# A change to a kernel

A Trainium2 kernel in Tile. Each change is traced through the code before it is run; then its result is given, and at the end why.

## The inputs

From the reference program:

~~~python
D_MODEL = 2048
BATCH = 1
SEQ = 512
DEPTH = 1
N_META = 16
EPS = 1e-6
MLA_HEADS = 16
Q_LORA = 512
KV_LORA = 512
QK_NOPE = 128
QK_ROPE = 64
V_HEAD = 128
ROPE_THETA = 10000.0
Q_BLOCK = 128
SSM_WIDTH = 1024
SSM_GROUP = 16
SSM_GROUPS = SSM_WIDTH // SSM_GROUP
SSM_STATE = 64
DT_MIN = 1e-3
DT_MAX = 1e-1
N_BRANCH = 2
D_FF = -(-8 * D_MODEL // (3 * 256)) * 256
OFF_Q = Q_LORA
OFF_KV = OFF_Q + KV_LORA
OFF_KR = OFF_KV + QK_ROPE
OFF_U = OFF_KR + SSM_WIDTH
IN_WIDTH = OFF_U + N_BRANCH * D_MODEL
kernel_name = "hybrid_mla_s5_gated_block"
~~~

## The kernel

This version passes the check below. Parts that the changes do not touch are left out, as marked.

~~~python
from contextlib import ExitStack
import numpy as np
import concourse.bacc as _bacc
import concourse.bass as bass
import concourse.tile as tile
from concourse import mybir
from concourse.bass_utils import run_bass_kernel_spmd
F32 = mybir.dt.float32
R = mybir.dt.float32r
BF = mybir.dt.bfloat16
I32 = mybir.dt.int32
AF = mybir.ActivationFunctionType
ALU = mybir.AluOpType
AX = mybir.AxisListType
P = 128
D = 2048
KT = 16
META = 16
SEQ = 512
T = META + SEQ
HT = T // 2
HEADS = 16
NFT = 44
NCH = 11
EPS = 1e-6
SCALE = (128 + 64) ** -0.5
NEG = -1.0e30
CL = 8
NC_ = T // CL
BP = 8
BG = 16
def _cols(w):
    k, m = w.shape
    nt, nb = m // P, k // 1024
    a = w.reshape(nb, 8, P, nt, P).transpose(3, 0, 2, 1, 4)
    return a.reshape(nt * nb, P, 1024)
def _prep(i):
    f = lambda n: np.asarray(i[n])
    x = f("x")[0]
    w_in = f("w_in")[0]
    h = np.concatenate([f("meta_tokens"), x], axis=0)
    xT = np.ascontiguousarray(h.T).reshape(KT, P, T)
    wq = f("w_q_up")[0].reshape(512, HEADS, 192)
    wkv = f("w_kv_up")[0].reshape(512, HEADS, 256)
    kt4 = lambda w: w.reshape(4, P, -1).transpose(1, 0, 2).reshape(P, -1)
    kr = w_in[:, 1024:1088]
    x1, x2 = kr[:, :32], kr[:, 32:]
    blocks = [
        _cols(w_in[:, 1088:2112]),
        _cols(w_in[:, 512:1024]),
        _cols(np.concatenate([x1, x2, x2, x1], axis=1)),
        _cols(w_in[:, 0:512]),
        _cols(w_in[:, 2112:6208]),
    ]
    for hd in range(HEADS):
        if hd % 4 == 0:
            a = wq[:, hd:hd + 4, 128:160].reshape(512, P)
            b = wq[:, hd:hd + 4, 160:192].reshape(512, P)
            blocks.append(np.concatenate([kt4(a), kt4(b)], axis=1)[None])
        blocks.append(np.concatenate([kt4(wkv[:, hd, :128]), kt4(wq[:, hd, :128])], axis=1)[None])
        if hd % 2 == 0:
            blocks.append(kt4(wkv[:, hd:hd + 2, 128:].reshape(512, 256))[None])
    blocks.append(_cols(f("w_attn_proj")[0]))
    gl = np.stack([_cols(f("w_glu_val")[0]), _cols(f("w_glu_gate")[0])], axis=1)
    blocks.append(gl.reshape(32, P, 1024))
    blocks.append(_cols(f("w_out")[0]))
    g = _cols(f("w_ffn_gate")[0]).reshape(NFT, 2, P, 1024)
    u = _cols(f("w_ffn_up")[0]).reshape(NFT, 2, P, 1024)
    gu = np.concatenate([g, u], axis=1)
    dn = f("w_ffn_down")[0].reshape(NCH, 4, P, 8, 2, P).transpose(0, 3, 2, 4, 1, 5).reshape(NCH, 8, P, 1024)
# ... lines 71 to 80 left out
    st = lambda v: v.reshape(32, 2, 64).transpose(1, 2, 0).reshape(P, 32)
# ... lines 82 to 85 left out
    def ct(v):
        c = v.transpose(0, 2, 1).reshape(32, 2, 64, 16).transpose(1, 2, 0, 3)
        o = np.zeros((2, 64, 32, 48), v.dtype)
        o[..., :16] = c
        o[0, :, :, 16:32] = c[0]
        o[1, :, :, 32:48] = c[1]
        return o.reshape(P, 32, 48)
# ... lines 93 to 97 left out
    half = 32
# ... lines 99 to 101 left out
    cs = np.stack([np.tile(cos, (4, 1)), np.tile(sin, (4, 1))], axis=1)
    kcs = np.concatenate([cos, cos, -sin, sin], axis=0)
# ... lines 104 to 109 left out
class Stream:
    RAW, HL, AHEAD = 3, 3, 2
    def __init__(self, nc, pool, ap):
        self.nc, self.pool, self.ap, self.n = nc, pool, ap, ap.shape[0]
        self.raw, self.hl = {}, {}
        self.nd = self.ns = self.cur = 0
    def load(self, upto):
        while self.nd < min(upto, self.n):
            b = self.nd
            t = self.pool.tile([P, 1024], F32, tag="wraw", name=f"wraw{b}", bufs=self.RAW)
            self.nc.sync.dma_start(t, self.ap[b])
            self.raw[b] = t
            self.nd += 1
    def split(self, upto):
        while self.ns < min(upto, self.n):
            b = self.ns
            self.load(b + 1)
            w = self.raw.pop(b)
            hi = self.pool.tile([P, 1024], R, tag="whi", name=f"whi{b}", bufs=self.HL)
            lo = self.pool.tile([P, 1024], R, tag="wlo", name=f"wlo{b}", bufs=self.HL)
            self.nc.scalar.activation(hi, w, AF.Copy)
            self.nc.vector.tensor_tensor(lo, w, hi, op=ALU.subtract)
            self.hl[b] = (hi, lo)
            self.ns += 1
    def use(self):
        b = self.cur
        self.cur += 1
        self.split(b + 1 + self.AHEAD)
        self.load(b + 1 + self.AHEAD + self.RAW)
        return self.hl.pop(b)
def build(tc, A, out):
    nc = tc.nc
    ctx = ExitStack()
    with ctx:
        sp = ctx.enter_context(tc.tile_pool(name="sp", bufs=1))
        pp = ctx.enter_context(tc.tile_pool(name="pp", bufs=1, space=bass.MemoryType.PSUM))
        dp = ctx.enter_context(tc.tile_pool(name="dp", bufs=1, space=bass.MemoryType.DRAM))
        ctx.enter_context(tc.manual_schedule())
        _emit(nc, sp, pp, dp, A, out)
def _emit(nc, sp, pp, dp, A, out):
    PE, ACT, DVE, POOL = nc.tensor, nc.scalar, nc.vector, nc.gpsimd
    cnt = [0]
    def sb(shape, dt, tag, bufs=1):
        cnt[0] += 1
        return sp.tile(shape, dt, tag=tag, name=f"{tag}_{cnt[0]}", bufs=bufs)
    BANKS = {"A": 2, "B": 2, "D": 1, "Q": 1, "V": 1}
    def ps(shape, tag):
        cnt[0] += 1
        return pp.tile(shape, F32, tag=tag, name=f"ps{tag}_{cnt[0]}", bufs=BANKS[tag])
    def ev(n=T, dt=F32):
        return sb([P, T], dt, "ev", bufs=3)[:, :n]
    def mm(o, l, r, start, stop):
        PE.matmul(o, lhsT=l, rhs=r, start=start, stop=stop)
    def hilo(hi, lo, src):
        ACT.activation(hi, src, AF.Copy)
        DVE.tensor_tensor(lo, src, hi, op=ALU.subtract)
    def tt(o, a, b, op, eng=DVE):
        eng.tensor_tensor(o, a, b, op=op)
    def stt(o, a, s, b, op0, op1):
        DVE.scalar_tensor_tensor(o, a, s, b, op0=op0, op1=op1)
    def ts(o, a, s1, s2, op0, op1=None):
        if op1 is None:
            DVE.tensor_scalar(o, a, s1, None, op0=op0)
        else:
            DVE.tensor_scalar(o, a, s1, s2, op0=op0, op1=op1)
    MUL, ADD, SUB = ALU.mult, ALU.add, ALU.subtract
    st = Stream(nc, sp, A["wst"])
    ud = dp.tile([1024, CL, NC_], F32, name="ud")
    yd = dp.tile([1024, CL, 64], F32, name="yd")
    kd = dp.tile([16, 64, CL, 16], F32, name="kd")
    sg = dp.tile([32, P, SEQ], F32, name="sg")
    gv = sb([P, 56], F32, "gv")
    nc.sync.dma_start(gv, A["gains"])
    ones = sb([P, P], F32, "ones")
    POOL.memset(ones, 1.0)
    bg_gen = [None]
    def bg(n=1):
        for _ in range(n):
            if bg_gen[0] is None:
                return
            try:
                next(bg_gen[0])
            except StopIteration:
                bg_gen[0] = None
    def dense(X, nk, outs, after=None):
        for b0 in range(0, nk, 8):
            hi, lo = st.use()
            for k in range(8):
                kt = b0 + k
                wh, wl = hi[:, k * P:(k + 1) * P], lo[:, k * P:(k + 1) * P]
                xt = X[kt]
                for o, c0, c1 in outs:
                    mm(o, wh, xt[:, 0, c0:c1], kt == 0, False)
                for o, c0, c1 in outs:
                    mm(o, wh, xt[:, 1, c0:c1], False, False)
                for o, c0, c1 in outs:
                    mm(o, wl, xt[:, 0, c0:c1], False, kt == nk - 1)
            bg()
            if after is not None:
                after()
    def sumsq(acc, src, first, n):
        if first:
            ACT.activation(acc[:, :n], src, AF.Square)
        else:
            q = ev(n)
            ACT.activation(q, src, AF.Square)
            tt(acc[:, :n], acc[:, :n], q, ADD, POOL)
    def rstd_of(acc, n, dim, dst, tags=("Q", "V")):
        cuts = [(0, n)] if n <= 512 else [(0, HT), (HT, T)]
        v = ev(n)
        for (a, b), tg in zip(cuts, tags):
            p = ps([P, 512], tg)
            mm(p[:, :b - a], ones, acc[:, a:b], True, True)
            ts(v[:, a:b], p[:, :b - a], 1.0 / dim, EPS, MUL, ADD)
        y = dst[:, :n]
        ACT.activation(y, v, AF.Abs_reciprocal_sqrt)
        tt(v, v, y, MUL)
        tt(v, v, y, MUL)
        ts(v, v, -0.5, 1.5, MUL, ADD)
        tt(y, y, v, MUL)
# ... lines 230 to 244 left out
    acc = sb([P, T], F32, "acc")
    rstd_x = sb([P, T], F32, "rstd")
    n = []
    for k in range(KT):
# ... lines 249 to 260 left out
        n.append(t)
    def evac_u(j, outs):
        u = ev()
        uv = u.rearrange("p (s c) -> p c s", s=CL)
        for o, c0, c1 in outs:
            r = rstd_x[:, c0:c1].rearrange("p (c s) -> p c s", s=CL)
            tt(uv[:, c0 // CL:c1 // CL], o.rearrange("p (c s) -> p c s", s=CL), r, MUL)
        POOL.dma_start(ud[j * P:(j + 1) * P].rearrange("f s c -> f (s c)"), u)
    def halves(tag0, tag1):
        return [(ps([P, 512], tag0)[:, :HT], 0, HT), (ps([P, 512], tag1)[:, :HT], HT, T)]
# ... lines 271 to 284 left out
    def cmul(o_re, o_im, a_re, a_im, b_re, b_im, t1, t2):
        tt(t1, a_re, b_re, MUL)
        tt(t2, a_im, b_im, MUL)
        tt(o_re, t1, t2, SUB)
        tt(t1, a_re, b_im, MUL)
        tt(t2, a_im, b_re, MUL)
        tt(o_im, t1, t2, ADD)
    MAGIC = 12582912.0
    def ssm():
        prm = sb([P, 3, 32], F32, "sprm")
        POOL.dma_start(prm, A["sprm"])
        lr, li, ls = prm[:, 0], prm[:, 1], prm[:, 2]
        w = sb([P, 16, 32], F32, "sw")
        wi = sb([P, 32], I32, "swi")
        yield
        def exp_(dst, x):
            xc, kf, r, e = w[:, 12], w[:, 13], w[:, 14], w[:, 15]
            ts(xc, x, 88.0, -87.0, ALU.min, ALU.max)
            ts(kf, xc, 1.4426950408889634, MAGIC, MUL, ADD)
            ts(kf, kf, -MAGIC, None, ADD)
            stt(r, kf, -0.693359375, xc, MUL, ADD)
            stt(r, kf, 2.12194440e-4, r, MUL, ADD)
            ts(e, r, 1.0 / 5040, None, MUL)
            for c in (1.0 / 720, 1.0 / 120, 1.0 / 24, 1.0 / 6, 0.5, 1.0):
                stt(e, e, c, r, ADD, MUL)
            ts(e, e, 1.0, None, ADD)
            ts(wi, kf, 127.0, 8388608.0, ADD, MUL)
            tt(e, e, wi.bitcast(F32), MUL)
            stt(dst, x, -87.0, e, ALU.is_ge, MUL)
        step, rr, th = w[:, 0], w[:, 1], w[:, 2:4]
        exp_(step, ls)
        yield
        tt(rr, lr, step, MUL)
        exp_(rr, rr)
        yield
        tt(w[:, 2], li, step, MUL)
        ts(w[:, 3], w[:, 2], 8.0, None, MUL)
        q, a, z = w[:, 4:6], w[:, 6:8], w[:, 8:10]
        sn, co, tA = w[:, 10:12], w[:, 12:14], w[:, 14:16]
        ts(q, th, 0.6366197723675814, MAGIC, MUL, ADD)
        ts(q, q, -MAGIC, None, ADD)
        stt(a, q, -1.5703125, th, MUL, ADD)
        stt(a, q, -4.837512969970703125e-4, a, MUL, ADD)
        stt(a, q, -7.54978995489188216e-8, a, MUL, ADD)
        ts(z, q, 0.25, MAGIC, MUL, ADD)
        ts(z, z, -MAGIC, None, ADD)
        stt(q, z, -4.0, q, MUL, ADD)
        tt(z, a, a, MUL)
        yield
        ts(sn, z, 1.0 / 362880, None, MUL)
        for c in (-1.0 / 5040, 1.0 / 120, -1.0 / 6):
            stt(sn, sn, c, z, ADD, MUL)
        stt(sn, sn, 1.0, a, ADD, MUL)
        ts(co, z, -1.0 / 3628800, None, MUL)
        for c in (1.0 / 40320, -1.0 / 720, 1.0 / 24, -0.5):
            stt(co, co, c, z, ADD, MUL)
        ts(co, co, 1.0, None, ADD)
        stt(tA, q, -1.0, q, MUL, ALU.max)
        ts(z, tA, -1.0, 1.0, MUL, ADD)
        ts(tA, tA, -1.0, 2.0, MUL, ADD)
        tt(q, q, tA, MUL)
        cs_, sn_ = w[:, 6:8], w[:, 2:4]
        yield
        tt(tA, sn, z, MUL)
        tt(sn_, co, q, MUL)
        tt(sn_, sn_, tA, ADD)
# ... lines 351 to 360 left out
        tt(pw[:, 1, :, 1], rr, sn_[:, 0], MUL)
        t1 = w[:, 8:12].rearrange("p a b -> p (a b)")
        t2 = w[:, 12:16].rearrange("p a b -> p (a b)")
        yield
        for m in (1, 2, 4):
            bc = lambda i: pw[:, i, :, m:m + 1].to_broadcast([P, 32, m])
            v1 = t1[:, :32 * m].rearrange("p (a b) -> p a b", b=m)
            v2 = t2[:, :32 * m].rearrange("p (a b) -> p a b", b=m)
            cmul(pw[:, 0, :, m + 1:2 * m + 1], pw[:, 1, :, m + 1:2 * m + 1],
                 pw[:, 0, :, 1:m + 1], pw[:, 1, :, 1:m + 1], bc(0), bc(1), v1, v2)
        tt(e8[:, 2], rr, rr, MUL)
        tt(e8[:, 2], e8[:, 2], e8[:, 2], MUL)
        tt(e8[:, 2], e8[:, 2], e8[:, 2], MUL)
        yield
        cf = sb([P, 2, 32], F32, "scf")
        nr, den, s1 = w[:, 8], w[:, 9], w[:, 10]
        ab_re, ab_im = pw[:, 0, :, 1], pw[:, 1, :, 1]
        ts(nr, ab_re, -1.0, None, ADD)
        tt(den, lr, lr, MUL)
        tt(s1, li, li, MUL)
# ... lines 381 to 387 left out
        tt(s1, nr, li, MUL)
        tt(cf[:, 1], cf[:, 1], s1, SUB)
        tt(cf[:, 1], cf[:, 1], den, MUL)
        yield
        for b in range(4):
            j0, g0 = b * BP, b * BG
            js = slice(j0, j0 + BP)
            Bt = sb([P, 2, BP, 16], F32, "sw")
            POOL.dma_start(Bt, A["sb"][:, :, js])
            Ct = sb([P, 2, BP, 48], F32, "sC")
            POOL.dma_start(Ct, A["sc"][:, :, js])
            Dg = sb([P, BG * 16], F32, "sK")
            POOL.dma_start(Dg, A["sd"][:, g0 * 16:(g0 + BG) * 16])
            U = sb([P, BG, NC_], F32, "U")
            for i in range(CL):
                POOL.dma_start(U[i * 16:(i + 1) * 16],
                               ud[g0 * 16:(g0 + BG) * 16, CL - 1 - i].rearrange("(g p) c -> p g c", p=16))
            yield
            T1 = sb([P, 2 * T], F32, "T1")
            T2 = sb([P, 2 * T], F32, "T2")
            cfb = lambda i: cf[:, i, js].unsqueeze(2).to_broadcast([P, BP, 48])
            c1 = T1[:, :BP * 48].rearrange("p (a b) -> p a b", b=48)
            c2 = T1[:, 512:512 + BP * 48].rearrange("p (a b) -> p a b", b=48)
            c3 = T2[:, :BP * 48].rearrange("p (a b) -> p a b", b=48)
            tt(c1, Ct[:, 0], cfb(0), MUL)
            tt(c2, Ct[:, 1], cfb(1), MUL)
            tt(c1, c1, c2, SUB)
            tt(c2, Ct[:, 0], cfb(1), MUL)
            tt(c3, Ct[:, 1], cfb(0), MUL)
            stt(Ct[:, 1], c2, -1.0, c3, MUL, SUB)
            DVE.tensor_copy(Ct[:, 0], c1)
            yield
            BL = sb([P, 2, BP, CL * 16], F32, "ssA")
            def expand(dst, src, k0, sign):
                pws = lambda i: pw[:, i, js, k0:k0 + CL].unsqueeze(3).to_broadcast([P, BP, CL, 16])
                sv = lambda i: src[:, i, :, 0:16].unsqueeze(2).to_broadcast([P, BP, CL, 16])
                d4 = lambda i: dst[:, i].rearrange("p j (s q) -> p j s q", q=16)
                f4 = lambda t: t[:, :BP * CL * 16].rearrange("p (j s q) -> p j s q", s=CL, q=16)
                a1, a2 = f4(T1), f4(T2)
                op_re, op_im = (SUB, ADD) if sign > 0 else (ADD, SUB)
                tt(a1, sv(0), pws(0), MUL)
                tt(a2, sv(1), pws(1), MUL)
                tt(d4(0), a1, a2, op_re)
                yield
                tt(a1, sv(1), pws(0), MUL)
                tt(a2, sv(0), pws(1), MUL)
                tt(d4(1), a1, a2, op_im)
                yield
            yield from expand(BL, Bt, 0, 1)
            yield
            pk = ps([P, 512], "Q")
            for j in range(BP):
                o = pk[:, j * 32:(j + 1) * 32]
                mm(o, BL[:, 0, j], Ct[:, 0, j, 16:48], True, False)
                mm(o, BL[:, 1, j], Ct[:, 1, j, 16:48], False, True)
            tt(Dg, pk[:, :BG * 16], Dg, ADD)
            for i in range(CL):
                POOL.dma_start(kd[:, g0:g0 + BG, i], Dg[i * 16:(i + 1) * 16].rearrange("p (g o) -> p g o", o=16))
            yield
            BT = sb([P, BP, 2, P], F32, "ssB")
            for j in range(0, BP, 2):
                pt = ps([P, 4, P], "B")
                for i in range(4):
                    PE.transpose(pt[:, i], BL[:, i % 2, j + i // 2], ident)
                ACT.activation(BT[:, j:j + 2].rearrange("p a b c -> p (a b) c"), pt, AF.Copy)
                yield
            ER = sb([P, 4, BP, NC_], F32, "ER")
            er, ei = ER[:, 0], ER[:, 2]
            POOL.memset(er[:, :, 0], 1.0)
            POOL.memset(ei[:, :, 0], 0.0)
            POOL.memset(ER[:, 3, :, 0], 0.0)
            DVE.tensor_copy(er[:, :, 1], e8[:, 0, js])
            DVE.tensor_copy(ei[:, :, 1], e8[:, 1, js])
            DVE.tensor_copy(ER[:, 3, :, 1:], e8[:, 2, js].unsqueeze(2).to_broadcast([P, BP, NC_ - 1]))
            m = 1
            while m + 1 < NC_:
                k = min(m, NC_ - 1 - m)
                v = lambda t: t[:, :BP * k].rearrange("p (a b) -> p a b", b=k)
                bc = lambda t: t[:, :, m:m + 1].to_broadcast([P, BP, k])
                cmul(er[:, :, m + 1:m + 1 + k], ei[:, :, m + 1:m + 1 + k], er[:, :, 1:1 + k], ei[:, :, 1:1 + k],
                     bc(er), bc(ei), v(T1), v(T2))
                m += k
                yield
            ts(ER[:, 1], ER[:, 2], -1.0, None, MUL)
            yield
            E3 = ER.rearrange("p a j c -> p a (j c)")
            V = sb([P, 2, T], F32, "v")
            W = sb([P, 2, T], F32, "w")
            m1 = T1.rearrange("p (a b) -> p a b", a=2)
            m2 = T2.rearrange("p (a b) -> p a b", a=2)
            for h in range(2):
                pS = ps([P, 2, 512], "D")
                for jl in range(4):
                    j = h * 4 + jl
                    for g2 in range(2):
                        for ri in range(2):
                            mm(pS[g2 * 64:(g2 + 1) * 64, ri, jl * NC_:(jl + 1) * NC_],
                               BT[:, j, ri, g2 * 64:(g2 + 1) * 64], U[:, 2 * j + g2], True, True)
                yield
                h0, h1 = h * HT, (h + 1) * HT
                S = pS[:, :, :HT]
                tt(m1[:, :, :HT], S, E3[:, 0:1, h0:h1].to_broadcast([P, 2, HT]), MUL)
                tt(m2[:, :, :HT], S[:, ::-1], E3[:, 2:0:-1, h0:h1], MUL)
                tt(V[:, :, h0:h1], m1[:, :, :HT], m2[:, :, :HT], ADD)
                yield
            for ri in range(2):
                DVE.tensor_tensor_scan(W[:, ri], E3[:, 3], V[:, ri], 0.0, op0=MUL, op1=ADD)
            yield
            tt(m1, W, E3[:, 0:1].to_broadcast([P, 2, T]), MUL)
            tt(m2, W[:, ::-1], E3[:, 1:3], MUL)
            yield
            tt(V, m1, m2, ADD)
            X4 = V.rearrange("p a (j c) -> p a j c", c=NC_)
            TT = sb([P, BG, P], F32, "ssB")
            POOL.memset(TT, 0.0)
            for i in range(CL):
                s = CL - 1 - i
                POOL.dma_start(TT[i * 16:(i + 1) * 16, :, s * 16:],
                               kd[:, g0:g0 + BG, 0:i + 1].rearrange("p g t o -> p g (t o)"))
            yield
            CLt = sb([P, 2, BP, P], F32, "ssA")
            yield from expand(CLt, Ct, 1, -1)
            yield
            Y = sb([P, BG, 64], F32, "T1")
            pys = [ps([P, BP, 64], "V"), ps([P, BP, 64], "Q")]
            for j in range(BP):
                for g2 in range(2):
                    r0, o = g2 * 64, pys[g2][:, j]
                    mm(o, TT[:, 2 * j + g2], U[:, 2 * j + g2, 2:66], True, False)
                    for ri in range(2):
                        mm(o, CLt[r0:r0 + 64, ri, j], X4[r0:r0 + 64, ri, j, 1:65], False, ri == 1)
                if j == 3:
                    yield
            for g2 in range(2):
                ACT.activation(Y[:, g2::2], pys[g2], AF.Copy)
            yield
            for t in range(CL):
                POOL.dma_start(yd[g0 * 16:(g0 + BG) * 16, t].rearrange("(g p) c -> p g c", p=16),
                               Y[t * 16:(t + 1) * 16])
            yield
    kvl = sb([P, 4, T], F32, "ssA")
    acc_kv = sb([P, T], F32, "acc")
    for j in range(4):
        o = halves("A", "B")
        dense(n, KT, o)
        for p, c0, c1 in o:
            tt(kvl[:, j, c0:c1], p, rstd_x[:, c0:c1], MUL)
        sumsq(acc_kv, kvl[:, j], j == 0, T)
    KS = sb([P, 2, T], R, "KS")
    o = halves("A", "B")
    dense(n, KT, o)
    kcs = ev()
    POOL.dma_start(kcs, A["kcs"])
    kr = ev()
    for p, c0, c1 in o:
        tt(kr[:, c0:c1], p, rstd_x[:, c0:c1], MUL)
    tt(kr, kr, kcs, MUL)
    krs = ev()
    POOL.dma_start(krs[0:64], kr[64:128])
    tt(kr[0:64], kr[0:64], krs[0:64], ADD)
    hilo(KS[0:64, 0], KS[0:64, 1], kr[0:64])
    POOL.dma_start(KS[64:128], KS[0:64])
    rs = ev()
    def normed(raw, acc_, nn, gcol, tag0):
        r = ev(nn)
        rstd_of(acc_, nn, 512, r)
        res = []
        for k in range(4):
            t = ev(nn)
            stt(t, raw[k], gv[:, gcol + k:gcol + k + 1], r, MUL, MUL)
            o_ = sb([P, 2, nn], R, f"H{tag0 + k}")
            hilo(o_[:, 0], o_[:, 1], t)
            res.append(o_)
        return res
    kvn = normed([kvl[:, k] for k in range(4)], acc_kv, T, 52, 4)
    q2 = [sb([P, 2, SEQ], F32, t) for t in ("v", "w")]
    ql = [q2[k // 2][:, k % 2] for k in range(4)]
    acc_q = sb([P, T], F32, "acc")
    bg_gen[0] = ssm()
    for j in range(4):
        p = ps([P, 512], "A")
        dense(n, KT, [(p, META, T)])
        tt(ql[j], p, rstd_x[:, META:], MUL)
        sumsq(acc_q, ql[j], j == 0, SEQ)
    qn = None
    for j in range(32):
        p = ps([P, 512], "A")
        dense(n, KT, [(p, META, T)], bg)
        if j == 0:
            qn = normed(ql, acc_q, SEQ, 48, 0)
        e = ev(SEQ)
        tt(e, p, rstd_x[:, META:], MUL)
        ACT.activation(e, e, AF.Sigmoid)
        POOL.dma_start(sg[j], e)
    bg(10 ** 6)
    raw = {}
    for tag, h0, c in (("ssA", 0, 4), ("ssB", 4, 4), ("T1", 8, 2), ("T2", 10, 2), ("v", 12, 2), ("w", 14, 2)):
        t = sb([P, c, SEQ], F32, tag)
        for i in range(c):
            raw[h0 + i] = t[:, i]
    cs = sb([P, 2, SEQ], F32, "sC")
    POOL.dma_start(cs, A["cs"][:, :, META:])
    QS = sb([P, 2, SEQ], R, "U")
    pt01 = sb([P, 2, 4, P], R, "S10")
    pt23a = sb([P, 2, 4, P], R, "S11")
    pt23b = sb([P, 2, 4, P], R, "S12")
    ptm = sb([16, 2, 4, P], R, "S13")
    POOL.memset(pt01[:, :, 0].bitcast(F32), 0.0)
    POOL.memset(pt23b[:, :, 0].bitcast(F32), 0.0)
    PB = [sb([P, 2, T], F32, "S14"), sb([P, 2, T], F32, "S15")]
    qt, kt_, vt, rope4 = {}, {}, {}, {}
    stats = sb([P, 4, 16], F32, "stats")
    def up_rope(grp):
        hi, lo = st.use()
        pab = [ps([P, 512], "A") for _ in range(2)]
        for i in range(2):
            for k in range(4):
                c = (i * 4 + k) * P
                wh, wl = hi[:, c:c + P], lo[:, c:c + P]
                mm(pab[i], wh, qn[k][:, 0], k == 0, False)
                mm(pab[i], wh, qn[k][:, 1], False, False)
                mm(pab[i], wl, qn[k][:, 0], False, k == 3)
        r4 = sb([P, 4, SEQ], R, "ER")
        c_, s_ = cs[:, 0], cs[:, 1]
        a0, b0, a1, b1 = ev(SEQ), ev(SEQ), ev(SEQ), sb([P, SEQ], F32, "acc")
        tt(a0, pab[0], c_, MUL)
        tt(a1, pab[0], s_, MUL)
        tt(b0, pab[1], s_, MUL)
        tt(b1, pab[1], c_, MUL)
        tt(a0, a0, b0, SUB)
        hilo(r4[:, 0], r4[:, 2], a0)
        tt(a1, a1, b1, ADD)
        hilo(r4[:, 1], r4[:, 3], a1)
        rope4[grp] = r4
    def load_qs(h):
        r4, i = rope4[h // 4], h % 4
        for c in range(4):
            POOL.dma_start(QS[c * 32:(c + 1) * 32, h % 2], r4[i * 32:(i + 1) * 32, c])
    wkq = {}
    def up_k(h):
        wkq[h] = st.use()
        hi, lo = wkq[h]
        t = sb([P, 2, T], R, f"S{2 + h % 2}")
        for c0, c1 in ((0, HT), (HT, T)):
            p = ps([P, 512], "A")[:, :HT]
            for k in range(4):
                wh, wl = hi[:, k * P:(k + 1) * P], lo[:, k * P:(k + 1) * P]
                mm(p, wh, kvn[k][:, 0, c0:c1], k == 0, False)
                mm(p, wh, kvn[k][:, 1, c0:c1], False, False)
                mm(p, wl, kvn[k][:, 0, c0:c1], False, k == 3)
            hilo(t[:, 0, c0:c1], t[:, 1, c0:c1], p)
        kt_[h] = t
    def up_q(h):
        hi, lo = wkq.pop(h)
        t = sb([P, 2, SEQ], R, f"S{h % 2}")
        p = ps([P, 512], "A")
        for k in range(4):
            c = (4 + k) * P
            wh, wl = hi[:, c:c + P], lo[:, c:c + P]
            mm(p, wh, qn[k][:, 0], k == 0, False)
            mm(p, wh, qn[k][:, 1], False, False)
            mm(p, wl, qn[k][:, 0], False, k == 3)
        hilo(t[:, 0], t[:, 1], p)
        qt[h] = t
    KB = [(0, META)] + [(META + P * i, META + P * (i + 1)) for i in range(4)]
    def up_v(pr):
        hi, lo = st.use()
        base = 4 + 3 * (pr % 2)
        tm = sb([16, 2, 256], R, f"S{base + 2}")
        ta = [sb([P, 2, 2, 256], R, f"S{base + i}") for i in range(2)]
        vt[pr] = (tm, ta)
        for grp in ((1, 2), (3, 4), (0,)):
            p = ps([P, 2, 256], "A")
            for i, kb in enumerate(grp):
                a, b = KB[kb]
                o = p[:b - a, i]
                for k in range(4):
                    wh, wl = hi[:, k * 256:(k + 1) * 256], lo[:, k * 256:(k + 1) * 256]
                    mm(o, kvn[k][:, 0, a:b], wh, k == 0, False)
                    mm(o, kvn[k][:, 1, a:b], wh, False, False)
                    mm(o, kvn[k][:, 0, a:b], wl, False, k == 3)
            if grp[0]:
                t = ta[grp[0] // 2]
                hilo(t[:, :, 0], t[:, :, 1], p)
            else:
                hilo(tm[:, 0], tm[:, 1], p[:16, 0])
    def scores(h, i):
        kend = META + P * (i + 1)
        q_, k_, qs = qt[h], kt_[h], QS[:, h % 2, i * P:(i + 1) * P]
        qc = slice(i * P, (i + 1) * P)
        if i < 3:
            p = ps([P, 512], "B")
            cuts = [(0, max(kend, 256), p)]
            view = p[:, :kend]
        else:
            p = ps([P, 2, 512], "D")
            cuts = [(0, HT, p[:, 0]), (HT, T, p[:, 1])]
            view = p[:, :, :HT]
        for a, b, o in cuts:
            o_ = o[:, :b - a]
            mm(o_, q_[:, 0, qc], k_[:, 0, a:b], True, False)
            mm(o_, q_[:, 0, qc], k_[:, 1, a:b], False, False)
            mm(o_, q_[:, 1, qc], k_[:, 0, a:b], False, False)
            mm(o_, qs, KS[:, 0, a:b], False, False)
            diag = b >= kend
            mm(o_, qs, KS[:, 1, a:b], False, not diag)
            if diag:
                c = kend - P - a
                mm(o[:, c:c + P], identb, mask, False, True)
        P_ = PB[i // 2][:, i % 2]
        if i < 3:
            Pv = P_[:, :kend]
        else:
            Pv = P_.rearrange("p (a b) -> p a b", a=2)
        s = stats[:, i]
        mx, nb, sm, rc = s[:, 0:1], s[:, 1:2], s[:, 2:3], s[:, 3:4]
        DVE.tensor_reduce(mx, view, axis=AX.X if i < 3 else AX.XY, op=ALU.max)
        ts(nb, mx, -SCALE, None, MUL)
        ACT.activation(Pv, view, AF.Exp, bias=nb, scale=SCALE, accum_out=sm)
        DVE.reciprocal(rc, sm)
        ts(P_[:, :kend], P_[:, :kend], rc, None, MUL)
    def pblk(i, kb):
        a, b = KB[kb]
        return PB[i // 2][:, i % 2, a:b]
    def tr(dst, lst, lo_, hi_, rows=P):
        p = ps([P, 4, P], "Q")
        for pos, i, kb in lst:
            PE.transpose(p[:rows, pos], pblk(i, kb), ident)
        hilo(dst[:rows, 0, lo_:hi_], dst[:rows, 1, lo_:hi_], p[:rows, lo_:hi_])
    pvt = {}
    def pv(h, pair):
        if pair == 0:
            pvt[h] = ps([P, 512], "V")
        o = pvt[h][:, pair * 256:(pair + 1) * 256]
        tm, ta = vt[h // 2]
        c = slice((h % 2) * P, (h % 2) * P + P)
        fl = lambda t, x, a: t[:, x, a:a + 2].rearrange("p a b -> p (a b)")
        items = [(tm[:, 0, c], tm[:, 1, c], fl(ptm, 0, 2 * pair), fl(ptm, 1, 2 * pair))]
        srcs = [(1, pt01, 2), (2, pt01, 0)] if pair == 0 else \
            [(1, pt23a, 0), (2, pt23a, 2), (3, pt23b, 2), (4, pt23b, 0)]
        for kb, t, a in srcs:
            v_ = ta[(kb - 1) // 2]
            items.append((v_[:, (kb - 1) % 2, 0, c], v_[:, (kb - 1) % 2, 1, c], fl(t, 0, a), fl(t, 1, a)))
        for n_, (vh, vl, ph, pl) in enumerate(items):
            mm(o, vh, ph, n_ == 0, False)
            mm(o, vh, pl, False, False)
            mm(o, vl, ph, False, n_ == len(items) - 1)
        if pair == 1:
            ACT.activation(raw[h], pvt.pop(h), AF.Copy)
    for i in range(-1, HEADS + 1):
        c, s, u = i - 1, i, i + 1
        hc, hs, hu = c >= 0, 0 <= s < HEADS, u < HEADS
        if hc:
            tr(pt01, [(1, 1, 2), (2, 0, 1), (3, 1, 1)], 1, 4)
        if hu and u % 4 == 0:
            up_rope(u // 4)
        if hu:
            up_k(u)
            load_qs(u)
        if hc:
            tr(ptm, [(0, 0, 0), (1, 1, 0), (2, 2, 0), (3, 3, 0)], 0, 4, 16)
        if hs:
            scores(s, 0)
            scores(s, 1)
        if hc:
            tr(pt23a, [(0, 2, 1), (1, 3, 1), (2, 2, 2), (3, 3, 2)], 0, 4)
        if hu:
            up_q(u)
        if hc:
            pv(c, 0)
            tr(pt23b, [(1, 3, 4), (2, 2, 3), (3, 3, 3)], 1, 4)
        if hs:
            scores(s, 2)
        if hu and u % 2 == 0:
            up_v(u // 2)
        if hc:
            pv(c, 1)
        if hs:
            scores(s, 3)
    def xtile(tag):
        t = sb([P, 2, SEQ], R, tag)
        return t
    at = []
    for h in range(HEADS):
# ... lines 772 to 774 left out
    def mixg(j):
        t = ev(SEQ)
        POOL.dma_start(t, sg[j])
        return t
    mr = []
    ym = []
    def pair_slot(lst, k):
        k %= 8
        if k >= 6:
            lst.append(sb([P, 2, SEQ], R, f"T{k - 5}"))
        elif k % 2 == 0:
            t = sb([P, 2, 2, SEQ], R, ("ssA", "ssB", "ER")[k // 2])
            lst.extend([t[:, 0], t[:, 1]])
    def load_y(k):
        t = ev(SEQ)
        POOL.dma_start(t, yd[k * P:(k + 1) * P].rearrange("f t c -> f (t c)"))
        g = sb([P, SEQ], F32, "acc")
        ACT.activation(g.rearrange("p (c t) -> p c t", t=CL), t.rearrange("p (t c) -> p c t", t=CL),
                       AF.Gelu_apprx_tanh)
        pair_slot(ym, k)
        hilo(ym[k][:, 0], ym[k][:, 1], g)
    nxt = mixg(0)
    for j in range(KT):
        p = ps([P, 512], "A")
        dense(at, KT, [(p, 0, SEQ)])
        s_ = nxt
# ... lines 801 to 810 left out
        pa, pb = ps([P, 512], "A"), ps([P, 512], "B")
        dense(yl, 8, [(pa, 0, SEQ)])
        dense(yl, 8, [(pb, 0, SEQ)])
        s_ = nxt
        e = sb([P, SEQ], F32, "acc")
# ... lines 816 to 824 left out
    def xres(j):
        t = ev(SEQ)
        POOL.dma_start(t, A["xT"][j][:, META:])
        return t
    acc_h = sb([P, T], F32, "acc")
# ... lines 830 to 832 left out
        p = ps([P, 512], "A")
        dense(mx_, KT, [(p, 0, SEQ)])
        s_ = nxt
# ... lines 836 to 853 left out
        pg = ps([P, 512], "A")
# ... lines 855 to 868 left out
    acc_f = sb([P, T], F32, "acc")
# ... lines 870 to 877 left out
                p = ps([P, 512], "Q" if i == 0 else "V")
# ... lines 879 to 900 left out
_INS = ["xT", "wst", "gains", "sprm", "sb", "sc", "sd", "cs", "kcs", "ident", "identb", "mask"]
def kernel(**inputs):
    arrays = _prep(inputs)
    nc = _bacc.Bacc("TRN2", target_bir_lowering=False, num_devices=1)
    aps = {k: nc.dram_tensor(f"in_{k}", arrays[k].shape, mybir.dt.from_np(arrays[k].dtype), kind="ExternalInput").ap()
           for k in _INS}
    out = nc.dram_tensor("out_0_dram", (KT, P, SEQ), F32, kind="ExternalOutput").ap()
    with tile.TileContext(nc) as tc:
        build(tc, aps, out)
    r = run_bass_kernel_spmd(nc, [{f"in_{k}": arrays[k] for k in _INS}], core_ids=[0])
    o = r.results[0]["out_0_dram"].reshape(D, SEQ)
    return np.ascontiguousarray(o.T).reshape(1, SEQ, D)
~~~

## The check

Each version is built for the chip and then run in the instruction-level simulator with its race detector on. The run must end, and the outputs must be finite and agree with the reference within bounds. A version can fail by a data race, a semaphore race, a deadlock, NaN or inf, wrong values, a read of memory that it has not written, or a refusal by the build. The simulator fills memory that was never written with NaN and refuses most reads of bytes that still belong to an earlier tile. Tile gives a tile its slot at its first write; tiles of one tag take their slots in the order in which the code first writes them, while other ready work may be reordered; a deadlock over slots is found when the kernel is built.

## Change 1, to the kernel above

~~~diff
--- before.py
+++ after.py
@@ -43,6 +43,10 @@
     wq = f("w_q_up")[0].reshape(512, HEADS, 192)
     wkv = f("w_kv_up")[0].reshape(512, HEADS, 256)
     kt4 = lambda w: w.reshape(4, P, -1).transpose(1, 0, 2).reshape(P, -1)
+    def rope(hd):
+        a = wq[:, hd:hd + 4, 128:160].reshape(512, P)
+        b = wq[:, hd:hd + 4, 160:192].reshape(512, P)
+        return np.concatenate([kt4(a), kt4(b)], axis=1)[None]
     kr = w_in[:, 1024:1088]
     x1, x2 = kr[:, :32], kr[:, 32:]
     blocks = [
@@ -53,13 +57,13 @@
         _cols(w_in[:, 2112:6208]),
     ]
     for hd in range(HEADS):
-        if hd % 4 == 0:
-            a = wq[:, hd:hd + 4, 128:160].reshape(512, P)
-            b = wq[:, hd:hd + 4, 160:192].reshape(512, P)
-            blocks.append(np.concatenate([kt4(a), kt4(b)], axis=1)[None])
+        if hd == 0:
+            blocks.append(rope(0))
         blocks.append(np.concatenate([kt4(wkv[:, hd, :128]), kt4(wq[:, hd, :128])], axis=1)[None])
         if hd % 2 == 0:
             blocks.append(kt4(wkv[:, hd:hd + 2, 128:].reshape(512, 256))[None])
+        elif hd % 4 == 3 and hd + 1 < HEADS:
+            blocks.append(rope(hd + 1))
     blocks.append(_cols(f("w_attn_proj")[0]))
     gl = np.stack([_cols(f("w_glu_val")[0]), _cols(f("w_glu_gate")[0])], axis=1)
     blocks.append(gl.reshape(32, P, 1024))
@@ -182,16 +186,20 @@
     nc.sync.dma_start(gv, A["gains"])
     ones = sb([P, P], F32, "ones")
     POOL.memset(ones, 1.0)
-    bg_gen = [None]
-    def bg(n=1):
-        for _ in range(n):
-            if bg_gen[0] is None:
-                return
+    bg_gen, credit, later = [None], [0.0], []
+    def bg(allow=3.6):
+        for item in list(later):
+            item[0] -= 1
+            if item[0] <= 0:
+                later.remove(item)
+                item[1]()
+        credit[0] = min(credit[0] + allow, allow)
+        while bg_gen[0] is not None and credit[0] > 0:
             try:
-                next(bg_gen[0])
+                credit[0] -= next(bg_gen[0])
             except StopIteration:
                 bg_gen[0] = None
-    def dense(X, nk, outs, after=None):
+    def dense(X, nk, outs):
         for b0 in range(0, nk, 8):
             hi, lo = st.use()
             for k in range(8):
@@ -205,8 +213,6 @@
                 for o, c0, c1 in outs:
                     mm(o, wl, xt[:, 0, c0:c1], False, kt == nk - 1)
             bg()
-            if after is not None:
-                after()
     def sumsq(acc, src, first, n):
         if first:
             ACT.activation(acc[:, :n], src, AF.Square)
@@ -296,7 +302,7 @@
         lr, li, ls = prm[:, 0], prm[:, 1], prm[:, 2]
         w = sb([P, 16, 32], F32, "sw")
         wi = sb([P, 32], I32, "swi")
-        yield
+        yield 0.1
         def exp_(dst, x):
             xc, kf, r, e = w[:, 12], w[:, 13], w[:, 14], w[:, 15]
             ts(xc, x, 88.0, -87.0, ALU.min, ALU.max)
@@ -313,10 +319,10 @@
             stt(dst, x, -87.0, e, ALU.is_ge, MUL)
         step, rr, th = w[:, 0], w[:, 1], w[:, 2:4]
         exp_(step, ls)
-        yield
+        yield 6
         tt(rr, lr, step, MUL)
         exp_(rr, rr)
-        yield
+        yield 6
         tt(w[:, 2], li, step, MUL)
         ts(w[:, 3], w[:, 2], 8.0, None, MUL)
         q, a, z = w[:, 4:6], w[:, 6:8], w[:, 8:10]
@@ -330,7 +336,7 @@
         ts(z, z, -MAGIC, None, ADD)
         stt(q, z, -4.0, q, MUL, ADD)
         tt(z, a, a, MUL)
-        yield
+        yield 3
         ts(sn, z, 1.0 / 362880, None, MUL)
         for c in (-1.0 / 5040, 1.0 / 120, -1.0 / 6):
             stt(sn, sn, c, z, ADD, MUL)
@@ -344,7 +350,7 @@
         ts(tA, tA, -1.0, 2.0, MUL, ADD)
         tt(q, q, tA, MUL)
         cs_, sn_ = w[:, 6:8], w[:, 2:4]
-        yield
+        yield 5
         tt(tA, sn, z, MUL)
         tt(sn_, co, q, MUL)
         tt(sn_, sn_, tA, ADD)
@@ -361,7 +367,7 @@
         tt(pw[:, 1, :, 1], rr, sn_[:, 0], MUL)
         t1 = w[:, 8:12].rearrange("p a b -> p (a b)")
         t2 = w[:, 12:16].rearrange("p a b -> p (a b)")
-        yield
+        yield 5
         for m in (1, 2, 4):
             bc = lambda i: pw[:, i, :, m:m + 1].to_broadcast([P, 32, m])
             v1 = t1[:, :32 * m].rearrange("p (a b) -> p a b", b=m)
@@ -371,7 +377,7 @@
         tt(e8[:, 2], rr, rr, MUL)
         tt(e8[:, 2], e8[:, 2], e8[:, 2], MUL)
         tt(e8[:, 2], e8[:, 2], e8[:, 2], MUL)
-        yield
+        yield 5
         cf = sb([P, 2, 32], F32, "scf")
         nr, den, s1 = w[:, 8], w[:, 9], w[:, 10]
         ab_re, ab_im = pw[:, 0, :, 1], pw[:, 1, :, 1]
@@ -388,10 +394,12 @@
         tt(s1, nr, li, MUL)
         tt(cf[:, 1], cf[:, 1], s1, SUB)
         tt(cf[:, 1], cf[:, 1], den, MUL)
-        yield
+        yield 4
         for b in range(4):
             j0, g0 = b * BP, b * BG
             js = slice(j0, j0 + BP)
+            while "kr" in left:
+                yield 3.3
             Bt = sb([P, 2, BP, 16], F32, "sw")
             POOL.dma_start(Bt, A["sb"][:, :, js])
             Ct = sb([P, 2, BP, 48], F32, "sC")
@@ -402,7 +410,7 @@
             for i in range(CL):
                 POOL.dma_start(U[i * 16:(i + 1) * 16],
                                ud[g0 * 16:(g0 + BG) * 16, CL - 1 - i].rearrange("(g p) c -> p g c", p=16))
-            yield
+            yield 7
             T1 = sb([P, 2 * T], F32, "T1")
             T2 = sb([P, 2 * T], F32, "T2")
             cfb = lambda i: cf[:, i, js].unsqueeze(2).to_broadcast([P, BP, 48])
@@ -416,7 +424,9 @@
             tt(c3, Ct[:, 1], cfb(0), MUL)
             stt(Ct[:, 1], c2, -1.0, c3, MUL, SUB)
             DVE.tensor_copy(Ct[:, 0], c1)
-            yield
+            yield 3.4
+            while any(x == "kv" or x[0] == 4 for x in left):
+                yield 3.3
             BL = sb([P, 2, BP, CL * 16], F32, "ssA")
             def expand(dst, src, k0, sign):
                 pws = lambda i: pw[:, i, js, k0:k0 + CL].unsqueeze(3).to_broadcast([P, BP, CL, 16])
@@ -428,13 +438,13 @@
                 tt(a1, sv(0), pws(0), MUL)
                 tt(a2, sv(1), pws(1), MUL)
                 tt(d4(0), a1, a2, op_re)
-                yield
+                yield 3.4
                 tt(a1, sv(1), pws(0), MUL)
                 tt(a2, sv(0), pws(1), MUL)
                 tt(d4(1), a1, a2, op_im)
-                yield
+                yield 3.4
             yield from expand(BL, Bt, 0, 1)
-            yield
+            yield 3.4
             pk = ps([P, 512], "Q")
             for j in range(BP):
                 o = pk[:, j * 32:(j + 1) * 32]
@@ -443,14 +453,14 @@
             tt(Dg, pk[:, :BG * 16], Dg, ADD)
             for i in range(CL):
                 POOL.dma_start(kd[:, g0:g0 + BG, i], Dg[i * 16:(i + 1) * 16].rearrange("p (g o) -> p g o", o=16))
-            yield
+            yield 0.4
             BT = sb([P, BP, 2, P], F32, "ssB")
             for j in range(0, BP, 2):
                 pt = ps([P, 4, P], "B")
                 for i in range(4):
                     PE.transpose(pt[:, i], BL[:, i % 2, j + i // 2], ident)
                 ACT.activation(BT[:, j:j + 2].rearrange("p a b c -> p (a b) c"), pt, AF.Copy)
-                yield
+                yield 0.1
             ER = sb([P, 4, BP, NC_], F32, "ER")
             er, ei = ER[:, 0], ER[:, 2]
             POOL.memset(er[:, :, 0], 1.0)
@@ -467,10 +477,12 @@
                 cmul(er[:, :, m + 1:m + 1 + k], ei[:, :, m + 1:m + 1 + k], er[:, :, 1:1 + k], ei[:, :, 1:1 + k],
                      bc(er), bc(ei), v(T1), v(T2))
                 m += k
-                yield
+                yield 0.5 + 0.05 * k
             ts(ER[:, 1], ER[:, 2], -1.0, None, MUL)
-            yield
+            yield 0.5
             E3 = ER.rearrange("p a j c -> p a (j c)")
+            while left:
+                yield 3.3
             V = sb([P, 2, T], F32, "v")
             W = sb([P, 2, T], F32, "w")
             m1 = T1.rearrange("p (a b) -> p a b", a=2)
@@ -479,23 +491,23 @@
                 pS = ps([P, 2, 512], "D")
                 for jl in range(4):
                     j = h * 4 + jl
-                    for g2 in range(2):
-                        for ri in range(2):
+                    for ri in range(2):
+                        for g2 in range(2):
                             mm(pS[g2 * 64:(g2 + 1) * 64, ri, jl * NC_:(jl + 1) * NC_],
                                BT[:, j, ri, g2 * 64:(g2 + 1) * 64], U[:, 2 * j + g2], True, True)
-                yield
+                yield 3.4
                 h0, h1 = h * HT, (h + 1) * HT
                 S = pS[:, :, :HT]
                 tt(m1[:, :, :HT], S, E3[:, 0:1, h0:h1].to_broadcast([P, 2, HT]), MUL)
                 tt(m2[:, :, :HT], S[:, ::-1], E3[:, 2:0:-1, h0:h1], MUL)
                 tt(V[:, :, h0:h1], m1[:, :, :HT], m2[:, :, :HT], ADD)
-                yield
+                yield 1.9
             for ri in range(2):
                 DVE.tensor_tensor_scan(W[:, ri], E3[:, 3], V[:, ri], 0.0, op0=MUL, op1=ADD)
-            yield
+            yield 1.3
             tt(m1, W, E3[:, 0:1].to_broadcast([P, 2, T]), MUL)
             tt(m2, W[:, ::-1], E3[:, 1:3], MUL)
-            yield
+            yield 2.4
             tt(V, m1, m2, ADD)
             X4 = V.rearrange("p a (j c) -> p a j c", c=NC_)
             TT = sb([P, BG, P], F32, "ssB")
@@ -504,27 +516,30 @@
                 s = CL - 1 - i
                 POOL.dma_start(TT[i * 16:(i + 1) * 16, :, s * 16:],
                                kd[:, g0:g0 + BG, 0:i + 1].rearrange("p g t o -> p g (t o)"))
-            yield
+            yield 1.3
             CLt = sb([P, 2, BP, P], F32, "ssA")
             yield from expand(CLt, Ct, 1, -1)
-            yield
+            yield 3.4
             Y = sb([P, BG, 64], F32, "T1")
             pys = [ps([P, BP, 64], "V"), ps([P, BP, 64], "Q")]
             for j in range(BP):
                 for g2 in range(2):
-                    r0, o = g2 * 64, pys[g2][:, j]
-                    mm(o, TT[:, 2 * j + g2], U[:, 2 * j + g2, 2:66], True, False)
-                    for ri in range(2):
-                        mm(o, CLt[r0:r0 + 64, ri, j], X4[r0:r0 + 64, ri, j, 1:65], False, ri == 1)
+                    mm(pys[g2][:, j], TT[:, 2 * j + g2], U[:, 2 * j + g2, 2:66], True, False)
+                for ri in range(2):
+                    for g2 in range(2):
+                        r = slice(g2 * 64, g2 * 64 + 64)
+                        mm(pys[g2][:, j], CLt[r, ri, j], X4[r, ri, j, 1:65], False, ri == 1)
                 if j == 3:
-                    yield
+                    yield 0.1
             for g2 in range(2):
                 ACT.activation(Y[:, g2::2], pys[g2], AF.Copy)
-            yield
+            yield 3.4
             for t in range(CL):
                 POOL.dma_start(yd[g0 * 16:(g0 + BG) * 16, t].rearrange("(g p) c -> p g c", p=16),
                                Y[t * 16:(t + 1) * 16])
-            yield
+            yield 0.1
+    left = {"kr", "kv", "q"}
+    bg_gen[0] = ssm()
     kvl = sb([P, 4, T], F32, "ssA")
     acc_kv = sb([P, T], F32, "acc")
     for j in range(4):
@@ -534,52 +549,60 @@
             tt(kvl[:, j, c0:c1], p, rstd_x[:, c0:c1], MUL)
         sumsq(acc_kv, kvl[:, j], j == 0, T)
     KS = sb([P, 2, T], R, "KS")
+    kcs = sb([P, T], F32, "T2")
+    POOL.dma_start(kcs, A["kcs"])
     o = halves("A", "B")
     dense(n, KT, o)
-    kcs = ev()
-    POOL.dma_start(kcs, A["kcs"])
-    kr = ev()
+    kr = sb([P, T], F32, "U")
     for p, c0, c1 in o:
         tt(kr[:, c0:c1], p, rstd_x[:, c0:c1], MUL)
     tt(kr, kr, kcs, MUL)
-    krs = ev()
-    POOL.dma_start(krs[0:64], kr[64:128])
-    tt(kr[0:64], kr[0:64], krs[0:64], ADD)
-    hilo(KS[0:64, 0], KS[0:64, 1], kr[0:64])
-    POOL.dma_start(KS[64:128], KS[0:64])
-    rs = ev()
-    def normed(raw, acc_, nn, gcol, tag0):
-        r = ev(nn)
+    krs = sb([64, T], F32, "T1")
+    POOL.dma_start(krs, kr[64:128])
+    def krope():
+        tt(kr[0:64], kr[0:64], krs, ADD)
+        hilo(KS[0:64, 0], KS[0:64, 1], kr[0:64])
+        POOL.dma_start(KS[64:128], KS[0:64])
+        left.discard("kr")
+    later.append([2, krope])
+    left.discard("kv")
+    def normed(raw, acc_, nn, gcol, tag0, per):
+        r = acc_[:, :nn]
         rstd_of(acc_, nn, 512, r)
-        res = []
-        for k in range(4):
+        res = [None] * 4
+        def piece(k):
             t = ev(nn)
             stt(t, raw[k], gv[:, gcol + k:gcol + k + 1], r, MUL, MUL)
-            o_ = sb([P, 2, nn], R, f"H{tag0 + k}")
-            hilo(o_[:, 0], o_[:, 1], t)
-            res.append(o_)
+            res[k] = sb([P, 2, nn], R, f"H{tag0 + k}")
+            hilo(res[k][:, 0], res[k][:, 1], t)
+            left.discard((tag0, k))
+        for k in range(4):
+            left.add((tag0, k))
+            later.append([1 + k // per, lambda k=k: piece(k)])
         return res
-    kvn = normed([kvl[:, k] for k in range(4)], acc_kv, T, 52, 4)
+    kvn = normed([kvl[:, k] for k in range(4)], acc_kv, T, 52, 4, 2)
     q2 = [sb([P, 2, SEQ], F32, t) for t in ("v", "w")]
     ql = [q2[k // 2][:, k % 2] for k in range(4)]
-    acc_q = sb([P, T], F32, "acc")
-    bg_gen[0] = ssm()
+    acc_q = None
     for j in range(4):
         p = ps([P, 512], "A")
         dense(n, KT, [(p, META, T)])
         tt(ql[j], p, rstd_x[:, META:], MUL)
+        if j == 0:
+            acc_q = sb([P, T], F32, "acc")
         sumsq(acc_q, ql[j], j == 0, SEQ)
     qn = None
     for j in range(32):
         p = ps([P, 512], "A")
-        dense(n, KT, [(p, META, T)], bg)
+        dense(n, KT, [(p, META, T)])
         if j == 0:
-            qn = normed(ql, acc_q, SEQ, 48, 0)
+            qn = normed(ql, acc_q, SEQ, 48, 0, 1)
+            left.discard("q")
         e = ev(SEQ)
         tt(e, p, rstd_x[:, META:], MUL)
         ACT.activation(e, e, AF.Sigmoid)
         POOL.dma_start(sg[j], e)
-    bg(10 ** 6)
+    bg(1e9)
     raw = {}
     for tag, h0, c in (("ssA", 0, 4), ("ssB", 4, 4), ("T1", 8, 2), ("T2", 10, 2), ("v", 12, 2), ("w", 14, 2)):
         t = sb([P, c, SEQ], F32, tag)
@@ -597,50 +620,52 @@
     PB = [sb([P, 2, T], F32, "S14"), sb([P, 2, T], F32, "S15")]
     qt, kt_, vt, rope4 = {}, {}, {}, {}
     stats = sb([P, 4, 16], F32, "stats")
+    ring = [0]
+    def up_ps(shape=(P, 512)):
+        ring[0] += 1
+        return ps(list(shape), ("A", "A", "Q")[ring[0] % 3])
+    rope_rest = []
     def up_rope(grp):
         hi, lo = st.use()
-        pab = [ps([P, 512], "A") for _ in range(2)]
+        r4 = sb([P, 4, SEQ], R, "ER")
+        rope4[grp] = r4
+        part = [ev(SEQ), ev(SEQ), ev(SEQ), sb([P, SEQ], F32, "acc")]
+        c_, s_ = cs[:, 0], cs[:, 1]
         for i in range(2):
+            p = up_ps()
             for k in range(4):
                 c = (i * 4 + k) * P
                 wh, wl = hi[:, c:c + P], lo[:, c:c + P]
-                mm(pab[i], wh, qn[k][:, 0], k == 0, False)
-                mm(pab[i], wh, qn[k][:, 1], False, False)
-                mm(pab[i], wl, qn[k][:, 0], False, k == 3)
-        r4 = sb([P, 4, SEQ], R, "ER")
-        c_, s_ = cs[:, 0], cs[:, 1]
-        a0, b0, a1, b1 = ev(SEQ), ev(SEQ), ev(SEQ), sb([P, SEQ], F32, "acc")
-        tt(a0, pab[0], c_, MUL)
-        tt(a1, pab[0], s_, MUL)
-        tt(b0, pab[1], s_, MUL)
-        tt(b1, pab[1], c_, MUL)
-        tt(a0, a0, b0, SUB)
-        hilo(r4[:, 0], r4[:, 2], a0)
-        tt(a1, a1, b1, ADD)
-        hilo(r4[:, 1], r4[:, 3], a1)
-        rope4[grp] = r4
+                mm(p, wh, qn[k][:, 0], k == 0, False)
+                mm(p, wh, qn[k][:, 1], False, False)
+                mm(p, wl, qn[k][:, 0], False, k == 3)
+            tt(part[i], p, (c_, s_)[i], MUL)
+            tt(part[2 + i], p, (s_, c_)[i], MUL)
+        rope_rest.append(lambda: (tt(part[0], part[0], part[1], SUB), hilo(r4[:, 0], r4[:, 2], part[0])))
+        rope_rest.append(lambda: (tt(part[2], part[2], part[3], ADD), hilo(r4[:, 1], r4[:, 3], part[2])))
     def load_qs(h):
         r4, i = rope4[h // 4], h % 4
         for c in range(4):
             POOL.dma_start(QS[c * 32:(c + 1) * 32, h % 2], r4[i * 32:(i + 1) * 32, c])
     wkq = {}
-    def up_k(h):
-        wkq[h] = st.use()
+    def up_k(h, half):
+        if half == 0:
+            wkq[h] = st.use()
+            kt_[h] = sb([P, 2, T], R, f"S{2 + h % 2}")
         hi, lo = wkq[h]
-        t = sb([P, 2, T], R, f"S{2 + h % 2}")
-        for c0, c1 in ((0, HT), (HT, T)):
-            p = ps([P, 512], "A")[:, :HT]
-            for k in range(4):
-                wh, wl = hi[:, k * P:(k + 1) * P], lo[:, k * P:(k + 1) * P]
-                mm(p, wh, kvn[k][:, 0, c0:c1], k == 0, False)
-                mm(p, wh, kvn[k][:, 1, c0:c1], False, False)
-                mm(p, wl, kvn[k][:, 0, c0:c1], False, k == 3)
-            hilo(t[:, 0, c0:c1], t[:, 1, c0:c1], p)
-        kt_[h] = t
+        t = kt_[h]
+        c0, c1 = half * HT, (half + 1) * HT
+        p = up_ps()[:, :HT]
+        for k in range(4):
+            wh, wl = hi[:, k * P:(k + 1) * P], lo[:, k * P:(k + 1) * P]
+            mm(p, wh, kvn[k][:, 0, c0:c1], k == 0, False)
+            mm(p, wh, kvn[k][:, 1, c0:c1], False, False)
+            mm(p, wl, kvn[k][:, 0, c0:c1], False, k == 3)
+        hilo(t[:, 0, c0:c1], t[:, 1, c0:c1], p)
     def up_q(h):
         hi, lo = wkq.pop(h)
         t = sb([P, 2, SEQ], R, f"S{h % 2}")
-        p = ps([P, 512], "A")
+        p = up_ps()
         for k in range(4):
             c = (4 + k) * P
             wh, wl = hi[:, c:c + P], lo[:, c:c + P]
@@ -657,7 +682,7 @@
         ta = [sb([P, 2, 2, 256], R, f"S{base + i}") for i in range(2)]
         vt[pr] = (tm, ta)
         for grp in ((1, 2), (3, 4), (0,)):
-            p = ps([P, 2, 256], "A")
+            p = up_ps((P, 2, 256))
             for i, kb in enumerate(grp):
                 a, b = KB[kb]
                 o = p[:b - a, i]
@@ -704,13 +729,20 @@
         DVE.tensor_reduce(mx, view, axis=AX.X if i < 3 else AX.XY, op=ALU.max)
         ts(nb, mx, -SCALE, None, MUL)
         ACT.activation(Pv, view, AF.Exp, bias=nb, scale=SCALE, accum_out=sm)
-        DVE.reciprocal(rc, sm)
-        ts(P_[:, :kend], P_[:, :kend], rc, None, MUL)
+        norm_prev()
+        def norm():
+            DVE.reciprocal(rc, sm)
+            ts(P_[:, :kend], P_[:, :kend], rc, None, MUL)
+        norms.append(norm)
+    norms = []
+    def norm_prev():
+        while norms:
+            norms.pop()()
     def pblk(i, kb):
         a, b = KB[kb]
         return PB[i // 2][:, i % 2, a:b]
     def tr(dst, lst, lo_, hi_, rows=P):
-        p = ps([P, 4, P], "Q")
+        p = up_ps((P, 4, P))
         for pos, i, kb in lst:
             PE.transpose(p[:rows, pos], pblk(i, kb), ident)
         hilo(dst[:rows, 0, lo_:hi_], dst[:rows, 1, lo_:hi_], p[:rows, lo_:hi_])
@@ -737,33 +769,45 @@
     for i in range(-1, HEADS + 1):
         c, s, u = i - 1, i, i + 1
         hc, hs, hu = c >= 0, 0 <= s < HEADS, u < HEADS
+        norm_prev()
         if hc:
             tr(pt01, [(1, 1, 2), (2, 0, 1), (3, 1, 1)], 1, 4)
-        if hu and u % 4 == 0:
-            up_rope(u // 4)
+        if i < 0:
+            up_rope(0)
         if hu:
-            up_k(u)
-            load_qs(u)
+            up_k(u, 0)
+        if rope_rest:
+            rope_rest.pop(0)()
         if hc:
             tr(ptm, [(0, 0, 0), (1, 1, 0), (2, 2, 0), (3, 3, 0)], 0, 4, 16)
+        if rope_rest:
+            rope_rest.pop(0)()
+        if hu:
+            load_qs(u)
+        if hu:
+            up_k(u, 1)
+        if hc:
+            tr(pt23a, [(0, 2, 1), (1, 3, 1), (2, 2, 2), (3, 3, 2)], 0, 4)
         if hs:
             scores(s, 0)
+        if hc:
+            tr(pt23b, [(1, 3, 4), (2, 2, 3), (3, 3, 3)], 1, 4)
+        if hs:
             scores(s, 1)
         if hc:
-            tr(pt23a, [(0, 2, 1), (1, 3, 1), (2, 2, 2), (3, 3, 2)], 0, 4)
+            pv(c, 0)
+        if hs:
+            scores(s, 2)
         if hu:
             up_q(u)
+        if hs:
+            scores(s, 3)
         if hc:
-            pv(c, 0)
-            tr(pt23b, [(1, 3, 4), (2, 2, 3), (3, 3, 3)], 1, 4)
-        if hs:
-            scores(s, 2)
+            pv(c, 1)
         if hu and u % 2 == 0:
             up_v(u // 2)
-        if hc:
-            pv(c, 1)
-        if hs:
-            scores(s, 3)
+        elif hu and u % 4 == 3 and u + 1 < HEADS:
+            up_rope((u + 1) // 4)
     def xtile(tag):
         t = sb([P, 2, SEQ], R, tag)
         return t
~~~

### Trace

1. Diff in order.
 - `_prep`: the append of the rope weight blocks for heads 4, 8, 12 moves to the end of the previous head's iteration.
 - `bg`: takes a credit, runs a `later` list first, expects numbers from the generator; `dense` loses `after`.
 - `ssm`: numeric yields; gates on `left`; matmul order changed in `pS` (tag D) and in `pys` (V, Q).
 - kv part: `ssm` starts before the kv dense calls; `kcs`, `kr`, `krs` move to tags T2, U, T1; `krope` is deferred.
 - `normed`: rstd is written into the `acc` tile itself; four deferred pieces; `acc_q` is created after j=0's dense.
 - Attention: `up_ps` ring over A, A, Q; `up_rope` split through `rope_rest`; `up_k` in halves; normalisation deferred through `norms`; loop body reordered.

2. Weight order. The host emits rope0, kq0, v0, kq1, kq2, v1, kq3, rope4, kq4, v2. The kernel takes `up_rope(0)`, `up_k(0,0)`, `up_v(0)` at u=0; `up_k` at u=1; `up_k`, `up_v` at u=2; `up_k`, `up_rope(1)` at u=3. At u=11 it takes `up_rope(3)`; at u=15 `u + 1 < HEADS` is false on both sides. The order agrees.
 Does holding kq's hi/lo until `up_q` starve the three whi slots? `use` of block b splits through b+2, which needs b-1 free; b-1 was read in an earlier iteration or by `up_rope(0)`. The next `use` needs b free, and stands after `up_q(u)`. No cycle.

3. `bg` mechanics. With credit at most 3.6 a gate `yield 3.3` ends the loop after at most two passes, so no endless spin. In `bg(1e9)` the gates must already be open; step 5 checks that. Every printed yield has a number, `expand` included. `later.remove(item)` meets the right entry, since the callables differ. The runs at 351-360 and 381-387 are unseen; the verdict does not lean on them.

4. Tags T1, T2, U. `kcs` takes T2 before the kr dense, `kr` takes U and `krs` T1 after it. Could `ssm` write U or T1 first, between the DMA into `krs` and `krope`? `while "kr" in left` stands before Bt, U, T1 and T2, and `left.discard("kr")` is the last line of `krope`. `kr` needs 528 floats in a 1056-float slot. `krs` is [64, T], filled whole by `kr[64:128]`, and the add reads exactly those 64 partitions, starting at 0 with `kr[0:64]`. The DMA's source half is not changed later. That is sound.

5. Deferred counts. After the kr dense, `later` is krope:2, pieces 0,1:1, pieces 2,3:2. The q dense j=0 makes two `bg` calls: the first runs pieces 0 and 1, the second runs krope and pieces 2 and 3. Only afterwards is `acc_q` created and first written, so the single acc slot, now holding r, has had all its readers. For q, after j=0 of the 32, pieces get 1, 2, 3, 4 and run during j=1 and j=2. No other `acc` tile is written in that stretch before `up_rope`. All of `left` is empty long before `bg(1e9)`.

6. Does `rstd_of(acc_, ..., r)` with r inside `acc_` destroy its input? For n=528 both cuts' matmuls read `acc[:, a:b]` before `ACT.activation(y, v, ...)` writes y, and after that only v and y are used. The write after read is tracked on the same tile. Values hold.

7. ssA: `kvl` is read by the pieces. `BL` waits while "kv" or a tuple with x[0]==4 is in `left`. "kv" is dropped just before `normed`, and no `bg` falls between that and the adding of the (4,k) entries. For the strings x[0] is a letter, so the test is legal. v and w: `ql` is read through (0,k); `while left` holds V and W until those are gone, and "q" leaves only after (0,k) were added. Closed both times.

8. PSUM across yields. `pys` holds V and Q over the j==3 yield; can `rstd_of` ask for Q in between? The second `rstd_of` runs before "q" is discarded, hence before the `while left` gate opens, and `pys` lies behind it. `pk` and `pt` are consumed in the step that fills them. `pS` uses D, which no dense after the start of `ssm` uses.

9. `pS` order: ri picks one of D's two banks and g2 the partition half; every matmul is start and stop, so a cleared bit harms no sum. In `pys`, g2=0 is bank V and g2=1 is bank Q. The two groups now open together lie in different banks; per bank the order remains TT, ri 0, ri 1. By the Trainium skill's PSUM page, clearing reaches only the written bank. Neighbouring row tiles 0-63 and 64-127 write V and Q. The row-tile collision on one bank is therefore not formed by adjacent half-row matmuls.

10. `up_rope`: part[0]=p0·c, part[2]=p0·s, part[1]=p1·s, part[3]=p1·c. Then part0−part1 and part2+part3 match the former a0−b0 and a1+b1. Three ev tiles and acc stay live into the next iteration; is another ev asked for meanwhile? `up_k`, `tr`, `scores`, `norm_prev` ask for none. `r4` (ER) is first written in the first pop, and the old r4's last reader, `load_qs(3)`, stands before `up_rope(1)`. Both pops precede `load_qs(u)`, also at i=-1. So QS never gets unfinished columns.

11. Attention probabilities. `norm` for block i runs after Exp of i+1; block 3's runs at the top of the next iteration, before `tr(pt01)`, and also at i=16. The closure keeps its own rc, sm, P_, kend, and stats columns are separate. Overwriting: `tr(pt01)` reads blocks 0,1, ptm all, pt23a 2,3, all before `scores(s,0)`; `tr(pt23b)` reads only 2,3, and `scores(s,2)` stands after it. `scores(s,1)` does not touch those.

12. Other buffers. `up_q(u)` before `scores(s,3)` writes S{u%2}, the other parity from `qt[s]`. `up_v(u//2)` follows `pv(c,1)`, and its base differs from the pair of c. The ring's Q use is free of ssm by then, and each `up_ps` tile is evacuated before the next ring call; V holds `pvt` from `pv(c,0)` to `pv(c,1)` alone. Banks still total 2+2+2+1+1=8. Both halves of `up_k(u)` are written before `scores(u)` one iteration later.

13. Weighing. No fault was followed to an end. The riskiest new access is the write of U, T1 and ssA by the earlier-started `ssm` over deferred readers; `while "kr" in left` and the test for "kv" or x[0]==4 close it. The forecast is a pass, with a remainder for unseen lines.

Verdict before the run: it passes the check (chance of passing: 87 in 100).

### Result

The version passed the check.

## Why change 1 passed

A near version deadlocked:

~~~text
DeadlockException: Deadlock detected!
Tile wraw42_2407 (needed by I-2408, InstDMACopy from kernel.py::124) is waiting for a slot of tag 'wraw' of pool 'sp' (bufs=3); all of that tag's slots are held by wraw39_2245, wraw40_2288, wraw41_2352.
Tile v_135_2314 (needed by I-2385, InstTensorTensor from kernel.py::171) is waiting for a slot of tag 'v' of pool 'sp' (bufs=1); all of that tag's slots are held by v_102_1836.
If the tiles on a line above must be live at the same time, raise bufs= for their tag or give some of them another tag.
  line 946, in kernel: with tile.TileContext(nc) as tc:
~~~

From that version to this one (the hunks that bear on the fault; 3 others are left out):

~~~diff
--- before.py
+++ after.py
@@ -424,5 +426,5 @@
             DVE.tensor_copy(Ct[:, 0], c1)
             yield 3.4
-            while left:
+            while any(x == "kv" or x[0] == 4 for x in left):
                 yield 3.3
             BL = sb([P, 2, BP, CL * 16], F32, "ssA")
@@ -480,4 +482,6 @@
             yield 0.5
             E3 = ER.rearrange("p a j c -> p a (j c)")
+            while left:
+                yield 3.3
             V = sb([P, 2, T], F32, "v")
             W = sb([P, 2, T], F32, "w")
@@ -535,5 +539,5 @@
                                Y[t * 16:(t + 1) * 16])
             yield 0.1
-    left = {"kv"}
+    left = {"kr", "kv", "q"}
     bg_gen[0] = ssm()
     kvl = sb([P, 4, T], F32, "ssA")
@@ -593,4 +598,5 @@
         if j == 0:
             qn = normed(ql, acc_q, SEQ, 48, 0, 1)
+            left.discard("q")
         e = ev(SEQ)
         tt(e, p, rstd_x[:, META:], MUL)
~~~

The tightest place is tag `v`. `q2` takes its single slot for `ql`, and `ssm` wants it again at `V = sb([P, 2, T], F32, "v")`. The last readers of `ql`, after the squares in `sumsq`, are the deferred pieces, each with `stt(t, raw[k], ...)` on DVE.

If V's first write, `tt(V[:, :, h0:h1], ...)`, is issued ahead of piece 0 or 1, DVE waits for a slot that only a later DVE instruction frees.

The near version did this. Its `left = {"kv"}` emptied during q's j=0, the (0,k) entries came only after j=0 of the 32, and no gate stood before V. The message says `v_135_2314` waits in I-2385, a TensorTensor, for the slot held by `v_102_1836`. By the printed code the first two tiles of that tag are the first `q2` tile and then V of b=0, so these are the holder and the waiter. The `wraw` line is likely a consequence: block 39's subtraction stands behind that DVE instruction.

Here "q" is in `left` from the start and is discarded only after `normed(ql, ...)` has added its (0,k) entries. `while left:` before V therefore holds until the last piece is emitted. The gate before BL may then be narrower, since BL needs only ssA, whose earlier tile `kvl` is guarded by "kv" and the (4,k) entries.

The rule comes from the message and Tile's slot rule. The Trainium skill's PSUM page states that VectorE's queue is strict FIFO.

The trace in hindsight. The forecast was right. Step 7 decided it: V and W wait at `while left`, and "q" leaves only after the (0,k) entries exist. It did not spell out the failure this prevents, a DVE write placed ahead of the readers that free its slot.

Step 5's counts recompute: kv pieces at 1, 1, 2, 2 and q pieces at 1, 2, 3, 4, two `bg` calls per dense.

The result settles the doubt over starting `ssm` early and over r inside `acc_`. Step 3 left the lines at 351-360 and 381-387 open; the pass closes them for the simulator only. The row-tile order in step 9 is not run on a chip.

To carry over. When background work starts earlier over single-slot tags, check that its gate stays shut from before the old tile's readers are registered until the last one is issued. Under `manual_schedule`, a flag set that can be empty between two groups of deferred readers lets a new first write get ahead of them on the same in-order engine.
